# Moving the output-gate row (the last third of the adaLN modulation) from the early projection ticks to the tail after the attention stages, with its staging buffers and waits re-placed

A Trainium2 kernel in raw Bass, reviewed for correctness before it was run.

## The reference

~~~python
import math
import jax, jax.numpy as jnp
from jax import lax
import numpy as np
D_MODEL = 1024
BATCH = 1
SEQ = 512
DEPTH = 1
HEAD_DIM = 64
ROPE_THETA = 10000.0
EPS = 1e-6
NEG_INF = -1e30
DSW_WINDOWS = (128, 512, 2048)
DSW_DILATIONS = (1, 4, 16)
DSW_GROUPS = 3
DSW_HEADS_PER_GROUP = D_MODEL // 128
DSW_HEADS = DSW_GROUPS * DSW_HEADS_PER_GROUP
DSW_QKV_WIDTH = DSW_HEADS * HEAD_DIM
DSW_OUT_WIDTH = DSW_HEADS_PER_GROUP * HEAD_DIM
DIFF_HEADS = D_MODEL // (2 * HEAD_DIM)
DIFF_QK_WIDTH = DIFF_HEADS * 2 * HEAD_DIM
DIFF_V_WIDTH = DIFF_HEADS * 2 * HEAD_DIM
Q_BLOCK = 128
IN_WIDTHS = (DSW_QKV_WIDTH, DSW_QKV_WIDTH, DSW_QKV_WIDTH, DSW_OUT_WIDTH,
             DIFF_QK_WIDTH, DIFF_QK_WIDTH, DIFF_V_WIDTH, DIFF_V_WIDTH,
             2 * D_MODEL)
IN_WIDTH = sum(IN_WIDTHS)
kernel_name = "hybrid_dilated_diff_attention_block"
def rms_norm(x, w):
    xf = x.astype(jnp.float32)
    y = xf * lax.rsqrt(jnp.mean(xf * xf, axis=-1, keepdims=True) + EPS)
    return (y * w.astype(jnp.float32)).astype(x.dtype)
def rope(x, positions):
    B, S = positions.shape
    half = x.shape[-1] // 2
    inv_freq = ROPE_THETA ** (-jnp.arange(half, dtype=jnp.float32) / half)
    ang = positions.astype(jnp.float32)[..., None] * inv_freq
    ang = ang.reshape((B, S) + (1,) * (x.ndim - 3) + (half,))
    cos, sin = jnp.cos(ang), jnp.sin(ang)
    xf = x.astype(jnp.float32)
    x1, x2 = xf[..., :half], xf[..., half:]
    out = jnp.concatenate([x1 * cos - x2 * sin, x2 * cos + x1 * sin], axis=-1)
    return out.astype(x.dtype)
def dilated_window_attention(q, k, v, window, dilation):
    B, S, H, Dh = q.shape
    r = window // (2 * dilation)
    L = S // dilation
    nb = -(-L // r)
    Lp = nb * r
    def to_blocks(t):
        t = t.reshape(B, L, dilation, H, Dh)
        t = jnp.pad(t, ((0, 0), (0, Lp - L), (0, 0), (0, 0), (0, 0)))
        return t.reshape(B, nb, r, dilation, H, Dh)
    def band(t):
        tp = jnp.pad(t, ((0, 0), (1, 1), (0, 0), (0, 0), (0, 0), (0, 0)))
        return jnp.concatenate([tp[:, :-2], tp[:, 1:-1], tp[:, 2:]], axis=2)
    qb = to_blocks(q)
    kw = band(to_blocks(k))
    vw = band(to_blocks(v))
    s = jnp.einsum('bnishe,bnjshe->bnshij', qb, kw).astype(jnp.float32) * (Dh ** -0.5)
    i = jnp.arange(r)[:, None]
    j = jnp.arange(3 * r)[None, :]
    lk = jnp.arange(nb)[:, None, None] * r + j[None] - r
    valid = (jnp.abs(j - r - i) <= r)[None] & (lk >= 0) & (lk < L)
    s = jnp.where(valid[None, :, None, None], s, NEG_INF)
    m = jnp.max(s, axis=-1, keepdims=True)
    p = jnp.exp(s - m)
    den = jnp.sum(p, axis=-1, keepdims=True)
    o = jnp.einsum('bnshij,bnjshe->bnishe', (p / den).astype(v.dtype), vw)
    lse = (m + jnp.log(den))[..., 0]
    o = o.reshape(B, Lp, dilation, H, Dh)[:, :L].reshape(B, S, H, Dh)
    lse = jnp.transpose(lse, (0, 1, 4, 2, 3)).reshape(B, Lp, dilation, H)[:, :L].reshape(B, S, H)
    return o, lse
def differential_attention(q, k, v, lam):
    B, S, H, _, Dh = q.shape
    nq = S // Q_BLOCK
    qblocks = jnp.moveaxis(q.reshape(B, nq, Q_BLOCK, H, 2, Dh), 1, 0)
    def one_block(qblk):
        s = jnp.einsum('bihce,bjhce->bhcij', qblk, k).astype(jnp.float32) * (Dh ** -0.5)
        p = jax.nn.softmax(s, axis=-1)
        a = p[:, :, 0] - lam * p[:, :, 1]
        return jnp.einsum('bhij,bjhe->bihe', a.astype(v.dtype), v)
    o = lax.map(one_block, qblocks)
    return jnp.moveaxis(o, 0, 1).reshape(B, S, H, 2 * Dh)
def hybrid_layer(x, c, positions, w_ada, b_ada, norm_pre, w_in, lambda_q1, lambda_k1,
                 lambda_q2, lambda_k2, diff_subln, w_proj_a, w_proj_b, w_out, norm_post,
                 lambda_init):
    B, S, D = x.shape
    mod = jax.nn.silu(c) @ w_ada + b_ada
    shift, scale, gate = jnp.split(mod, 3, axis=-1)
    h = rms_norm(x, norm_pre) * (1.0 + scale[:, None]) + shift[:, None]
    proj = h @ w_in
    points, acc = [], 0
    for wdt in IN_WIDTHS[:-1]:
        acc += wdt
        points.append(acc)
    qa, ka, va, za, qd, kd, vd, zd, gm = jnp.split(proj, points, axis=-1)
    qa = rope(qa.reshape(B, S, DSW_HEADS, HEAD_DIM), positions)
    ka = rope(ka.reshape(B, S, DSW_HEADS, HEAD_DIM), positions)
    va = va.reshape(B, S, DSW_HEADS, HEAD_DIM)
    outs, lses = [], []
    for g, (win, dil) in enumerate(zip(DSW_WINDOWS, DSW_DILATIONS)):
        sl = slice(g * DSW_HEADS_PER_GROUP, (g + 1) * DSW_HEADS_PER_GROUP)
        o_g, lse_g = dilated_window_attention(qa[:, :, sl], ka[:, :, sl], va[:, :, sl], win, dil)
        outs.append(o_g)
        lses.append(lse_g)
    alpha = jax.nn.softmax(jnp.stack(lses), axis=0)
    ya = jnp.sum(alpha[..., None] * jnp.stack(outs).astype(jnp.float32), axis=0)
    ya = ya.astype(x.dtype).reshape(B, S, DSW_OUT_WIDTH) * jax.nn.silu(za)
    pa = ya @ w_proj_a
    qd = rope(qd.reshape(B, S, DIFF_HEADS, 2, HEAD_DIM), positions)
    kd = rope(kd.reshape(B, S, DIFF_HEADS, 2, HEAD_DIM), positions)
    vd = vd.reshape(B, S, DIFF_HEADS, 2 * HEAD_DIM)
    f32 = jnp.float32
    lam = (jnp.exp(jnp.sum(lambda_q1.astype(f32) * lambda_k1.astype(f32)))
           - jnp.exp(jnp.sum(lambda_q2.astype(f32) * lambda_k2.astype(f32))) + lambda_init)
    yd = differential_attention(qd, kd, vd, lam)
    yd = rms_norm(yd, diff_subln) * (1.0 - lambda_init)
    yd = yd.reshape(B, S, DIFF_V_WIDTH) * jax.nn.silu(zd)
    pb = yd @ w_proj_b
    ga, gb = jnp.split(jax.nn.sigmoid(gm), 2, axis=-1)
    y = (ga * pa + gb * pb) @ w_out
    y = rms_norm(y, norm_post)
    return x + gate[:, None] * y
def setup_inputs(seed: int = 0) -> dict:
    key = jax.random.key(seed)
    ks = jax.random.split(key, 20)
    D = D_MODEL
    nrm = jax.random.normal
    x = nrm(ks[0], (BATCH, SEQ, D), jnp.float32)
    c = nrm(ks[1], (BATCH, D), jnp.float32)
    positions = (jnp.arange(SEQ, dtype=jnp.int32)[None, :]
                 + jax.random.randint(ks[2], (BATCH, 1), 0, 1024, dtype=jnp.int32))
    w_ada = nrm(ks[3], (DEPTH, D, 3 * D), jnp.float32) * (0.5 * D ** -0.5)
    b_ada = nrm(ks[4], (DEPTH, 3 * D), jnp.float32) * 0.02
    norm_pre = 1.0 + 0.01 * nrm(ks[5], (DEPTH, D), jnp.float32)
    w_in = nrm(ks[6], (DEPTH, D, IN_WIDTH), jnp.float32) * D ** -0.5
    lambda_q1 = nrm(ks[7], (DEPTH, HEAD_DIM), jnp.float32) * 0.1
    lambda_k1 = nrm(ks[8], (DEPTH, HEAD_DIM), jnp.float32) * 0.1
    lambda_q2 = nrm(ks[9], (DEPTH, HEAD_DIM), jnp.float32) * 0.1
    lambda_k2 = nrm(ks[10], (DEPTH, HEAD_DIM), jnp.float32) * 0.1
    diff_subln = 1.0 + 0.01 * nrm(ks[11], (DEPTH, 2 * HEAD_DIM), jnp.float32)
    w_proj_a = nrm(ks[12], (DEPTH, DSW_OUT_WIDTH, D), jnp.float32) * DSW_OUT_WIDTH ** -0.5
    w_proj_b = nrm(ks[13], (DEPTH, DIFF_V_WIDTH, D), jnp.float32) * DIFF_V_WIDTH ** -0.5
    w_out = nrm(ks[14], (DEPTH, D, D), jnp.float32) * D ** -0.5
    norm_post = 1.0 + 0.01 * nrm(ks[15], (DEPTH, D), jnp.float32)
    return {"x": x, "c": c, "positions": positions, "w_ada": w_ada, "b_ada": b_ada,
            "norm_pre": norm_pre, "w_in": w_in, "lambda_q1": lambda_q1, "lambda_k1": lambda_k1,
            "lambda_q2": lambda_q2, "lambda_k2": lambda_k2, "diff_subln": diff_subln,
            "w_proj_a": w_proj_a, "w_proj_b": w_proj_b, "w_out": w_out, "norm_post": norm_post}
def reference(x, c, positions, w_ada, b_ada, norm_pre, w_in, lambda_q1, lambda_k1,
              lambda_q2, lambda_k2, diff_subln, w_proj_a, w_proj_b, w_out, norm_post):
    for l in range(DEPTH):
        lambda_init = 0.8 - 0.6 * math.exp(-0.3 * l)
        x = hybrid_layer(x, c, positions, w_ada[l], b_ada[l], norm_pre[l], w_in[l],
                         lambda_q1[l], lambda_k1[l], lambda_q2[l], lambda_k2[l], diff_subln[l],
                         w_proj_a[l], w_proj_b[l], w_out[l], norm_post[l], lambda_init)
    return x
_drawn_inputs = setup_inputs
def setup_inputs(seed=0):
    import zlib
    import numpy as np
    out = dict(_drawn_inputs(seed))
    spreads = {}
    factors = {'norm_pre': 8.0,
     'lambda_q1': 63.904,
     'lambda_k1': 64.0,
     'lambda_q2': 32.01,
     'lambda_k2': 49.104,
     'diff_subln': 64.0,
     'norm_post': 47.441}
    for name, (base, spread) in spreads.items():
        noise = np.random.default_rng([zlib.crc32(name.encode()), seed]).standard_normal(out[name].shape)
        drawn = base * np.exp(spread * noise) if base else spread * noise
        out[name] = __import__('jax').numpy.asarray(drawn.astype(out[name].dtype))
    for name, factor in factors.items():
        out[name] = (out[name] * factor).astype(out[name].dtype)
    return out
~~~

## The kernel before

This version passed the check below.

Parts that the change does not touch are left out, as marked.

~~~python
from contextlib import ExitStack
import numpy as np
import concourse.bass as bass
from concourse import mybir
from concourse.alu_op_type import AluOpType as ALU
ACT = mybir.ActivationFunctionType
F32 = mybir.dt.float32
F32R = mybir.dt.float32r
BF16 = mybir.dt.bfloat16
I32 = mybir.dt.int32
AX_X = mybir.AxisListType.X
P = 128
D = 1024
S = 512
KT = D // P
NT = S // P
HD = 64
BW = 256
EPS = 1e-6
SCALE = HD ** -0.5
NEG = -1e30
LAMBDA_INIT = 0.8 - 0.6
RAW = 3
OW = 4 * HD + 8
ROUND = 1.5 * 2.0 ** 23
TWO_PI = (6.28125, 0.0019340515136718750, 1.2556557655334473e-06, 2 * np.pi - 6.28125 - 0.0019340515136718750 - 1.2556557655334473e-06)
PI_BELOW = 3.1415925
QA, KA, VA, ZA = 0, 1536, 3072, 4608
QD, KD, VD, ZD = 5120, 6144, 7168, 8192
GA, GB = 9216, 10240
N_WIN, N_DIFF = 6, 4
STAGES = N_WIN + N_DIFF
# ... lines 33 to 51 left out
def plan():
# ... lines 53 to 103 left out
    for one in steps:
        if one.group < 3 and one.head % 2 == 0:
            one.twin = steps[one.s + 1]
    return blocks, tiles, start_tick, end, t0, steps
def build(nc, x, c, positions, w_ada, b_ada, norm_pre, w_in, lambda_q1, lambda_k1, lambda_q2,
          lambda_k2, diff_subln, w_proj_a, w_proj_b, w_out, norm_post, rope_rows, out):
    blocks, tiles, start_tick, END, T0, steps = plan()
    NB = len(blocks)
    def by_tick(items, at):
        found = {}
        for i in items:
            found.setdefault(at(i), []).append(i)
        return lambda t: found.get(t, [])
    tiles_done = by_tick(tiles, lambda t: t.last)
    scores_at = by_tick(steps, lambda s: s.scores)
    trans_at = by_tick(steps, lambda s: s.trans)
    pv_at = by_tick(steps, lambda s: s.pv)
    head_ends = [s for s in steps if s.last]
    diff_ends = [s for s in head_ends if s.group == 3]
    scale_at = by_tick(diff_ends, lambda s: s.pv + (3 if s is not diff_ends[-1] else 2))
    def free_turn(tick):
        while trans_at(tick):
            tick += 1
        return tick
    y_at = by_tick(diff_ends, lambda s: free_turn(s.pv + (4 if s is not diff_ends[-1] else 3)))
    mix_tick = [T0[7] + 4 + at for at in (0, 16, 24, 32)]
    mix_at = by_tick(range(NT), lambda tt: mix_tick[tt])
    mix_turn_at = by_tick(range(NT), lambda tt: free_turn(mix_tick[tt] + 4))
    vt_at = by_tick([t for t in tiles if t.kind == "vt"], lambda t: free_turn(t.last + (1 if t.j else 2)))
    G_TICK = 36
    N_CH = 4
    gate_row_at = by_tick(range(2), lambda i: G_TICK + KT + 1 + i)
    ya_split_tick = T0[10] + 4
    LAST_TICK = max(END, max(s.pv for s in steps) + 5)
    prep = {}
    for q in ((0, 0), (1, 0), (2, 0), (0, 1), (1, 1), (2, 1), (3, 0), (3, 1)):
        prep.setdefault(-1, []).append(q)
    for b in range(4, NB):
        for h in range(blocks[b].nk // 4):
            prep.setdefault(start_tick[b - 1] + h, []).append((b, h))
    OUT_ORDER = (NB + 2, NB + 3, NB + 1, NB)
    for i, b in enumerate(OUT_ORDER):
        for h in range(2):
            prep.setdefault(start_tick[NB - 2] + 2 * i + h, []).append((b, h))
    prep_at = lambda t: prep.get(t, [])
    halves = [q for t in sorted(prep) for q in prep[t]]
    half_no = {q: n for n, q in enumerate(halves)}
    block_halves = [q for q in halves if q[0] < NB]
    out_halves = [q for q in halves if q[0] >= NB]
    block_no = {q: n for n, q in enumerate(block_halves)}
    out_no = {q: n for n, q in enumerate(out_halves)}
    FIRST_LO = ([(0, 0), (1, 0), (0, 1), (1, 1), (2, 0), (2, 1)], [(0, 2), (1, 2), (0, 3), (1, 3)], [(2, 2), (2, 3)],
# ... lines 156 to 159 left out
    for b in range(NB):
        assert all((b, h) in half_no for h in range(blocks[b].nk // 4))
    turned_no = {}
    for t in range(LAST_TICK + 1):
        for s in trans_at(t):
# ... lines 165 to 194 left out
    B_MIXED = {2 * t.which + t.j: MIXED[t.u] + 1 for t in tiles if t.kind == "b"}
    G_DONE = {(t.kind[1], t.which, t.j): g_no[t.u] + 1 for t in tiles if t.kind in ("ga", "gb")}
    Z_DONE = {2 * t.which + t.j: z_no[t.u] + 1 for t in tiles if t.kind == "zd"}
    DIFF_S0 = min(s.s for s in steps if s.group == 3)
    A_FIRST = min(t.b for t in tiles if t.kind == "a")
    B_FIRST = min(t.b for t in tiles if t.kind == "b")
# ... lines 201 to 204 left out
    ROWS_STORED = n
# ... lines 206 to 216 left out
    scratch = nc.dram_tensor("window_rows", (N_WIN, S, OW), F32, kind="Internal").ap()
    trig_rows = nc.dram_tensor("trig_rows", (NT, HD // 2, 3, P), F32, kind="Internal").ap()
    with ExitStack() as ctx:
        def sb(name, shape, dt=F32, on=ctx):
            return on.enter_context(nc.sbuf_tensor(name, shape, dt))
        def sem(name):
            return ctx.enter_context(nc.semaphore(name))
        proj = ctx.enter_context(nc.psum_tensor("proj", [P, 4, S], F32))
        score = ctx.enter_context(nc.psum_tensor("score", [P, 2, S], F32))
        turned = ctx.enter_context(nc.psum_tensor("turned", [P, S], F32))
        sums = ctx.enter_context(nc.psum_tensor("sums", [P, S], F32))
# ... lines 228 to 303 left out
        early.close()
        late.close()
        yd_late = [sb(f"yd_late_{w}", [P, 2, S], F32R) for w in ("hi", "lo")]
        g_hi = sb("g_hi", [P, KT, S], F32R)
        g_lo = sb("g_lo", [P, KT, S], F32R)
        gap = sb("gap", [P, 1024])
        gates = sb("gates", [P, 2, 4, S])
        ya = [sb(f"ya_{w}", [P, NT, S], F32R) for w in ("hi", "lo")]
        yd = [sb(f"yd_{w}", [P, 6, S], F32R) for w in ("hi", "lo")]
        stage_mem = lambda n: odd if n % 2 else even
        c_loaded = sem("c_loaded")
        rows_loaded = sem("rows_loaded")
        small_loaded = sem("small_loaded")
        pos_loaded = sem("pos_loaded")
        x_loaded = [sem(f"x_loaded{i}") for i in range(NT)]
        ada_loaded = [[sem(f"ada_loaded{ch}_{i}") for i in range(KT)] for ch in range(N_CH)]
        raw_loaded = [sem(f"raw_loaded{i}") for i in range(RAW)]
        first_loaded = [sem(f"first_loaded{i}") for i in range(RAW)]
        piece_loaded = [sem(f"piece_loaded{i}") for i in range(4)]
        gate_rows_loaded = sem("gate_rows_loaded")
        first_swapped = [sem(f"first_swapped{i}") for i in range(2)]
        trig_stored = sem("trig_stored")
        trig_loaded = sem("trig_loaded")
        swapped = [sem(f"swapped{i}") for i in range(4)]
        rows_stored = sem("rows_stored")
        rows_in_loaded = sem("rows_in_loaded")
        mix_in_loaded = sem("mix_in_loaded")
        x_again = [sem(f"x_again{i}") for i in range(2)]
        out_stored = [sem(f"out_stored{i}") for i in range(2)]
        const_done = sem("const_done")
        pool_chain = sem("pool_chain")
        h_lo_done = sem("h_lo_done")
        h_lo_pool = sem("h_lo_pool")
        x_pow_done = sem("x_pow_done")
        w_lo_done = sem("w_lo_done")
        out_lo_done = sem("out_lo_done")
        rope_cos_done = sem("rope_cos_done")
        pow_done = sem("pow_done")
        merged_done = sem("merged_done")
        ya_lo_done = sem("ya_lo_done")
        yd_lo_done = sem("yd_lo_done")
        g_lo_done = sem("g_lo_done")
        act_tanh_c = sem("act_tanh_c")
# ... lines 347 to 412 left out
        def in_order(dst, tile):
# ... lines 414 to 418 left out
            if pairs is None:
                return [(dst, lambda t: t)]
            return [(dst[:, a:b], (lambda t, lo=lo, hi=hi: t[:, lo:hi])) for (a, b), (lo, hi) in pairs]
        def vt_parts(half, tile):
            return stage_mem(tile.which)["v"][:, :, half, tile.j * P:(tile.j + 1) * P]
        def w_place(half):
            b, h = half
            if b == 2:
                return [block2_hi[:, 4 * h:4 * h + 4, :], block2_lo[h][:]]
            if b == 3:
                hi = odd["v"][:].rearrange("p t w e -> p (t w e)")
                lo = odd["k"][1 - h][:].rearrange("p j s -> p (j s)")
                return [w.rearrange("p (k n) -> p k n", k=4) for w in (hi[:, h * 4 * BW:(h + 1) * 4 * BW], lo)]
            if b <= NB:
                return [w[:, b % 2, 4 * h:4 * h + 4, :] for w in (w_hi, w_lo)]
            if b == NB + 1:
                flat = [w[:].rearrange("p m s -> p (m s)") for w in ya]
                return [w[:, h * 4 * BW:(h + 1) * 4 * BW].rearrange("p (k n) -> p k n", k=4) for w in flat]
            flat = [w[:].rearrange("p k s -> p (k s)") for w in (h_hi, h_lo)]
            at = (b - NB - 2) * KT * BW + h * 4 * BW
            return [w[:, at:at + 4 * BW].rearrange("p (k n) -> p k n", k=4) for w in flat]
        PASSES = ((0, 0), (0, 1), (1, 0))
        xt = zd
        pos, angle, turns, complement = [merged[:, i * P:(i + 1) * P] for i in range(4)]
        trig = mstat[:].rearrange("p a b -> p (a b)").rearrange("p (a n) -> p a n", a=3)
        lam_in = rows_in[:, 4, 0:4 * HD].rearrange("p (i e) -> p i e", i=4)
        def turn_place(k):
            return score[:, k, :] if k < 2 else proj[:, k - 2, :] if k < 6 else turned[:]
        def raw_place(n):
            return first_raw[:, n - 3, :, :] if 3 <= n < 6 else raw[:, n % RAW, :, :]
        def raw_free(engine, half):
            if half[0] < NB:
                engine.wait_ge(w_lo_done, half_cut[half])
            else:
                engine.wait_ge(out_lo_done, out_no[half] + 1)
        def h_lo_wait(engine, k):
            if k in (2, 3):
                engine.wait_ge(h_lo_pool, k - 1)
            else:
                engine.wait_ge(h_lo_done, k + 1 if k < 2 else k - 1)
        def xt_wait(engine, k):
            if k in (4, 5):
                engine.wait_ge(xt_dve, k - 3)
            else:
                engine.wait_ge(xt_act, {6: 1, 2: 2, 7: 3, 3: 4}[k])
        def first_v(i):
            return score[:, i, :].rearrange("p (j e) -> p j e", j=2)
        def bank_of(tile):
            if tile.kind == "v" and tile.which == 0:
                return score[:, tile.j // 2, (tile.j % 2) * BW:(tile.j % 2 + 1) * BW]
            return proj[:, tile.u % 4, 0:BW] if tile.kind == "v" else proj[:, tile.u % 4, :]
        def rope_place(tile):
            n = rope_no[tile.u]
            return (zd[:, n, :], zd[:, 4 + n, :]) if n < 4 else (rope_x2[:, n % 2, :], rope_s2[:, n % 2, :])
        def cos_place(tile):
            n = rope_no[tile.u]
# ... lines 475 to 487 left out
        def _(sp):
# ... lines 489 to 530 left out
            def swap_heads(tile):
                n = rope_no[tile.u]
                sp.wait_ge(rope_copied, n + 1)
                if n >= 6:
                    sp.wait_ge(rope_done, n - 1)
                at, other = rope_place(tile)
                for i in range(4):
                    j = i ^ 1
                    sp.dma_start(other[32 * i:32 * i + 32, :], at[32 * j:32 * j + 32, :]).then_inc(swapped[n % 4], 16)
            def store_rows(stage):
                sp.wait_ge(sums_copied, 4 * (stage + 1))
# ... lines 542 to 546 left out
                else:
                    sp.dma_start(dst.rearrange("(i c) f -> i c f", c=4), rows_out[:]).then_inc(rows_stored, 16)
            next_half = len(prep_at(-1)) + RAW
            for n in range(6, next_half):
                if n == 9:
                    for pair in range(2):
                        sp.wait_ge(rope_copied, 2 * pair + 2)
                        for i in range(4):
                            j = i ^ 1
                            sp.dma_start(zd[32 * i:32 * i + 32, 4 + 2 * pair:6 + 2 * pair, :],
                                         zd[32 * j:32 * j + 32, 2 * pair:2 * pair + 2, :]).then_inc(first_swapped[pair], 16)
                load_half(n)
            w_ada_rows = w_ada[0].rearrange("(a p) n -> p a n", p=P)
            for t in range(8, LAST_TICK + 1):
                for half in prep_at(t):
                    if next_half < len(halves):
                        load_half(next_half)
                        next_half += 1
                for tile in tiles_done(t):
                    if tile.kind in "qk":
                        swap_heads(tile)
                for s in pv_at(t):
                    if s.last and s.head == 3:
                        store_rows(s.stage)
                if t == G_TICK - 1:
                    sp.wait_ge(rope_done, 4)
                    for kk in range(4):
                        sp.dma_start(zd[:, 2 * kk:2 * kk + 2, :].rearrange("p a s -> p (a s)"),
                                     w_ada_rows[:, kk, 2 * D:3 * D]).then_inc(piece_loaded[kk], 16)
                    za_rows = za[:].rearrange("p (r a) s -> p r (a s)", r=2)
                    sp.dma_start(za_rows[:, 0, :], b_ada[0, 2 * D:3 * D].partition_broadcast(P)).then_inc(gate_rows_loaded, 16)
                    sp.dma_start(za_rows[:, 1, :], norm_post[0].partition_broadcast(P)).then_inc(gate_rows_loaded, 16)
                if G_TICK <= t < G_TICK + 4:
                    kk = t - G_TICK
                    sp.wait_ge(piece_added, kk + 1)
                    sp.dma_start(zd[:, 2 * kk:2 * kk + 2, :].rearrange("p a s -> p (a s)"),
                                 w_ada_rows[:, kk + 4, 2 * D:3 * D]).then_inc(piece_loaded[kk], 16)
                for tt in mix_at(t + 2):
                    sp.wait_ge(rows_stored, ROWS_STORED)
                    if tt:
                        sp.wait_ge(merged_done, tt)
                    else:
                        for i in range(NT):
                            sp.dma_start(mix_in[:, i, :, :], scratch[:, i * P:(i + 1) * P, 4 * HD:OW].rearrange("n p f -> p n f")).then_inc(mix_in_loaded, 16)
                    sp.dma_start(rows_in[:], scratch[:, tt * P:(tt + 1) * P, :].rearrange("n p f -> p n f")).then_inc(rows_in_loaded, 16)
            while next_half < len(halves):
                load_half(next_half)
                next_half += 1
            sp.wait_ge(yd_lo_done, 8)
            slot = lambda i: zd[:, 2 * i:2 * i + 2, :].rearrange("p a s -> p (a s)")
            for tt in range(2):
                sp.dma_start(slot(tt), x[0, tt * P:(tt + 1) * P, :]).then_inc(x_again[tt], 16)
            for tt in range(NT):
                for n_h, i in enumerate((1, 0)):
                    sp.wait_ge(out_done, 2 * tt + n_h + 1)
                    sp.dma_start(out[0, tt * P:(tt + 1) * P, i * S:(i + 1) * S],
                                 zd[:, 2 * (2 + tt % 2) + i, :]).then_inc(out_stored[tt % 2], 16)
                if tt + 2 < NT:
                    sp.dma_start(slot(tt % 2), x[0, (tt + 2) * P:(tt + 3) * P, :]).then_inc(x_again[tt % 2], 16)
# ... lines 606 to 608 left out
        def _(pool):
# ... lines 610 to 663 left out
            for t in range(8, LAST_TICK + 1):
                for tile in rope_at(t) if t >= 12 else []:
                    swapped_wait(pool, tile)
                    at = rope_place(tile)[0]
                    nc.gpsimd.tensor_tensor(at, at, cos_t[:], ALU.mult).then_inc(rope_cos_done, 1)
                for half in prep_at(t):
                    if half[0] < NB:
# ... lines 671 to 700 left out
                for tt in mix_at(t - 2):
                    sum_ = merged[:].rearrange("p (n f) -> p n f", n=2)
                    part = lambda g: rows_in[:, 2 * g:2 * g + 2, 0:4 * HD]
                    if tt:
                        pool.wait_ge(t_filled, turned_no["ya", tt - 1] + 1)
                    link(nc.gpsimd.tensor_tensor(sum_, part(0), part(1), ALU.add))
                    nc.gpsimd.tensor_tensor(sum_, sum_, part(2), ALU.add).then_inc(merged_done, 1)
                if t == ya_split_tick:
                    for m in range(NT):
                        pool.wait_ge(ya_hi_done, m + 1)
                        nc.gpsimd.tensor_tensor(ya[1][:, m, :], za[:, m, :], ya[0][:, m, :].bitcast(F32),
                                                ALU.subtract).then_inc(ya_lo_done, 1)
                for tile in tiles_done(t - 1):
                    if tile.kind == "b":
# ... lines 715 to 729 left out
        def _(act):
# ... lines 731 to 804 left out
            def rope_copy(tile):
                n = rope_no[tile.u]
                act.wait_ge(proj_done, tile.u + 1)
                if n >= 6:
                    act.wait_ge(rope_done, n - 1)
                nc.scalar.activation(rope_place(tile)[0], proj[:, tile.u % 4, :], ACT.Copy,
                                     scale=SCALE if tile.kind == "q" else 1.0).then_inc(rope_copied, 1)
            def rope_cut(tile):
                n = rope_no[tile.u]
                if tile.which >= 2:
                    act.wait_ge(pv_done, last_step[tile.which - 2] + 1)
                act.wait_ge(rope_done, n + 1)
                dst = stage_mem(tile.which)[tile.kind][0]
                nc.scalar.activation(dst[:, tile.j, :], rope_o[:], ACT.Copy).then_inc(rope_hi_done, 1)
            def leave_bank(tile):
# ... lines 820 to 824 left out
                    return
                act.wait_ge(proj_done, tile.u + 1)
                if tile.kind == "vt":
                    n = vt_no[tile.u]
                    if n >= 2:
                        act.wait_ge(t_filled, turned_no["vt", vt_tiles[n - 2].u] + 1)
                    nc.scalar.activation(head_sums[:, tile.j, :].rearrange("p (c i) -> p c i", c=4),
                                         bank.rearrange("p (i c) -> p c i", c=4), ACT.Copy).then_inc(vt_copied, 1)
                elif tile.kind == "v":
                    if tile.which >= 2:
                        act.wait_ge(pv_done, last_step[tile.which - 2] + 1)
                    dst = stage_mem(tile.which)["v"]
                    if tile.which == 0:
                        if tile.j % 2:
                            nc.scalar.activation(dst[:, tile.j - 1:tile.j + 1, 0, :], first_v(tile.j // 2), ACT.Copy).then_inc(v_hi_done, 2)
                    else:
                        nc.scalar.activation(dst[:, tile.j, 0, :], bank[:, 0:BW], ACT.Copy).then_inc(v_hi_done, 1)
                elif tile.kind == "zd":
                    if tile.u == min(t.u for t in tiles if t.kind == "zd"):
                        act.wait_ge(piece_added, KT)
                    nc.scalar.activation(zd[:, 2 * tile.which + tile.j, :], bank, ACT.Tanh, scale=0.5).then_inc(tanh_done, 1)
                elif tile.kind == "za":
                    if tile.which == 0 and tile.j == 0:
                        act.wait_ge(gate_row_done, 1)
                    nc.scalar.activation(za[:, 2 * tile.which + tile.j, :], bank, ACT.Tanh, scale=0.5).then_inc(tanh_done, 1)
                else:
                    slot = gates[:, tile.which % 2, 2 * (tile.kind == "gb") + tile.j, :]
                    if tile.which < 2:
                        act.wait_ge(pv_done, last_step[STAGES - 2] + 1)
                        act.wait_ge(rope_lo_done, mults_of[STAGES - 1] + 1)
                        act.wait_ge(t_read, turned_no["ya", NT - 1] + 1)
                    else:
                        act.wait_ge(g_lo_done, 2 * (tile.which - 2) + 2)
                    nc.scalar.activation(slot, bank, ACT.Tanh, scale=0.5).then_inc(tanh_done, 1)
            def exps(s):
                act.wait_ge(max_done, s.s + 1)
                if s.s >= 2:
                    act.wait_ge(t_filled, turned_no["step", s.s - 2] + 1)
                if s.group == 3:
                    for i in range(2):
                        ins = nc.scalar.activation(probs[:, s.s % 2, i, :], score[:, i, :], ACT.Exp,
                                                   bias=dstat[:, s.s % 2, i:i + 1],
# ... lines 867 to 877 left out
            def turned_hi(s):
                act.wait_ge(t_filled, turned_no["step", s.s] + 1)
                if s.s >= 2:
                    act.wait_ge(pv_done, s.s - 1)
                nc.scalar.activation(at_hi[:, s.s % 2, :], turned[:], ACT.Copy).then_inc(t_hi_done, 1)
            def vt_hi(tile):
                if tile.which >= 2:
                    act.wait_ge(pv_done, last_step[tile.which - 2] + 1)
                act.wait_ge(t_filled, turned_no["vt", tile.u] + 1)
                nc.scalar.activation(vt_parts(0, tile), turned[:].rearrange("p (c e) -> p c e", c=4),
                                     ACT.Copy).then_inc(vt_hi_done, 1)
# ... lines 889 to 896 left out
            def cut_y(n):
                act.wait_ge(t_read, turned_no["y", diff_ends[n].hd] + 1)
                nc.scalar.activation(yd_at(0, n), zd[:, n, :], ACT.Copy).then_inc(yd_hi_done, 1)
            for pair in range(2):
                cut_hi(halves[6 + pair])
# ... lines 902 to 904 left out
            for t in range(8, LAST_TICK + 1):
# ... lines 906 to 926 left out
                if t == ya_split_tick:
                    act.wait_ge(pv_done, last_step[STAGES - 2] + 1)
                    act.wait_ge(t_read, turned_no["ya", NT - 1] + 1)
                    act.wait_ge(rope_lo_done, mults_of[STAGES - 1] + 1)
                    for m in range(NT):
                        nc.scalar.activation(ya[0][:, m, :], za[:, m, :], ACT.Copy).then_inc(ya_hi_done, 1)
                if t > ya_split_tick and n_y < 6:
                    cut_y(n_y)
                    n_y += 1
                for s in y_at(t):
                    if diff_ends.index(s) == 7:
                        act.wait_ge(pv_done, len(steps))
                        cut_y(6)
                        cut_y(7)
                for tile in tiles_done(t):
                    if tile.kind == "b":
                        n = 2 * tile.which + tile.j
                        act.wait_ge(ab_mixed, B_MIXED[n])
                        if n == 0:
                            act.wait_ge(pv_done, len(steps))
                            act.wait_ge(t_read, len(turned_no))
                        nc.scalar.activation(g_hi[:, n, :], gates[:, tile.which % 2, tile.j, :], ACT.Copy).then_inc(g_hi_done, 1)
            for tt in range(NT):
                for n_h, i in enumerate((1, 0)):
                    act.wait_ge(y_done, 2 * tt + n_h + 1)
                    if tt or n_h:
                        act.wait_ge(out_squares, 2 * tt + n_h)
                    nc.scalar.activation(za[:, i, :], proj[:, 2 * (tt % 2) + i, :], ACT.Square,
                                         accum_out=st[:, 24 + 2 * tt + i:25 + 2 * tt + i]).then_inc(out_squares, 1)
        @block.vector
        def _(dve):
            n_chain = [0]
            def link(ins):
                n_chain[0] += 1
                ins.then_inc(chain, 1)
                dve.wait_ge(chain, n_chain[0])
            tt_ = nc.vector.tensor_tensor
            ts_ = nc.vector.tensor_scalar
            stt = nc.vector.scalar_tensor_tensor
            dve.wait_ge(rows_turned, 1)
            nc.vector.tensor_copy(cols[:, 0:KT], sums[:, 0:KT]).then_inc(cols_done, 1)
# ... lines 968 to 993 left out
            def modulate(ch):
# ... lines 995 to 998 left out
                link(stt(out=ab[:, 0, ks], in0=ab[:, 0, ks], scalar=1.0, in1=at(32), op0=ALU.add, op1=ALU.mult))
                tt_(ab[:, 1, ks], sums[:, 4 * ch + 2:4 * ch + 4], at(8), ALU.add).then_inc(ab_done, 1)
            def h_rest(k):
                dve.wait_ge(h_hi_done, k + 1)
# ... lines 1003 to 1010 left out
            def angle_rest():
                for part in TWO_PI:
                    link(stt(out=angle, in0=turns, scalar=-part, in1=angle, op0=ALU.mult, op1=ALU.add))
                ts_(angle, angle, PI_BELOW, -PI_BELOW, ALU.min, ALU.max).then_inc(angle_done, 1)
                dve.wait_ge(angle_done, 1)
                link(stt(out=complement, in0=angle, scalar=-1.0, in1=angle, op0=ALU.mult, op1=ALU.max))
# ... lines 1017 to 1082 left out
            def rope_add(tile):
# ... lines 1084 to 1092 left out
                for dst, view in in_order(rope_o[:], tile):
                    ins = tt_(dst, view(cos_place(tile)), view(other), ALU.add)
                ins.then_inc(rope_done, 1)
            def rope_cut(tile):
                n = rope_no[tile.u]
# ... lines 1098 to 1156 left out
            def turned_lo(s):
# ... lines 1158 to 1160 left out
                tt_(at_lo[:, s.s % 2, :], turned[:], at_hi[:, s.s % 2, :].bitcast(F32),
                    ALU.subtract).then_inc(t_read, 1)
            def vt_lo(tile):
                dve.wait_ge(vt_hi_done, vt_no[tile.u] + 1)
                tt_(vt_parts(1, tile), turned[:].rearrange("p (c e) -> p c e", c=4), vt_parts(0, tile).bitcast(F32),
                    ALU.subtract).then_inc(t_read, 1)
            def copy_sums(s):
                dve.wait_ge(pv_done, s.s + 1)
                if s.group == 3:
                    n = diff_ends.index(next(e for e in diff_ends if e.hd == s.hd))
                    if n >= 2:
                        dve.wait_ge(t_filled, turned_no["y", s.hd - 2] + 1)
                    at = 2 * P * (s.part % 2)
                    nc.vector.tensor_reduce(head_sums[:, s.hd % 2, s.part * P:(s.part + 1) * P],
# ... lines 1175 to 1198 left out
            def gate_head(s):
                n = diff_ends.index(s)
                dve.wait_ge(t_filled, turned_no["y", s.hd] + 1)
                dve.wait_ge(z_done, Z_DONE[n])
                stt(out=zd[:, n, :], in0=turned[:], scalar=cols[:, 41:42], in1=zd[:, n, :],
                    op0=ALU.mult, op1=ALU.mult).then_inc(t_read, 1)
            def merge_weights():
                dve.wait_ge(mix_in_loaded, 16 * NT)
# ... lines 1207 to 1223 left out
            def gate_merged(tt):
                dve.wait_ge(t_filled, turned_no["ya", tt] + 1)
                dve.wait_ge(z_done, 4)
                part = za[:, :, tt * P:(tt + 1) * P]
                tt_(part, turned[:].rearrange("p (m s) -> p m s", m=NT), part, ALU.mult).then_inc(t_read, 1)
            for tile in tiles[:4]:
                first_cos(tile)
            n_y = 0
            for t in range(8, LAST_TICK + 1):
                if t == 12:
                    lambda_dots()
                if t == 24:
                    lambda_end()
                for s in scores_at(t) if t >= T0[2] else []:
                    maxima(s)
                for tile in rope_lo_at(t):
                    rope_cut(tile)
                for s in scores_at(t) if t < T0[2] else []:
                    maxima(s)
                for tile in rope_add_at(t):
                    if tile.u >= 4:
                        rope_add(tile)
                for s in scores_at(t):
                    if s.group == 3:
                        join(s)
                for tile in tiles_done(t):
                    if tile.b == 2:
                        leave_bank(tile)
                for tile in rope_at(t):
                    rope_turn(tile)
                    if tile.u < 4:
                        rope_add(tile)
                for s in scale_at(t):
                    scale_head(s)
                if G_TICK <= t < G_TICK + KT:
                    kk = t - G_TICK
                    dve.wait_ge(piece_loaded[kk % 4], 16 * (kk // 4 + 1))
                    piece = zd[:, 2 * (kk % 4):2 * (kk % 4) + 2, :].rearrange("p a s -> p (a s)")
                    if kk == 0:
                        ts_(gate_row[:], piece, silu_c[:, 1, 0:1], None, ALU.mult).then_inc(piece_added, 1)
                    else:
                        dve.wait_ge(piece_added, kk)
                        stt(out=gate_row[:], in0=piece, scalar=silu_c[:, 1, kk:kk + 1], in1=gate_row[:],
                            op0=ALU.mult, op1=ALU.add).then_inc(piece_added, 1)
                for tile in tiles_done(t):
                    if tile.b != 2:
                        leave_bank(tile)
                for half in prep_at(t) if t >= start_tick[NB - 2] else []:
                    if half[0] >= NB:
                        out_lo(half)
                for s in trans_at(t):
                    turned_lo(s)
                for s in pv_at(t):
                    if s.copies:
                        copy_sums(s)
                    if s.last and s.group == 3:
                        peak(s)
                for tile in vt_at(t):
# ... lines 1282 to 1288 left out
                for i in gate_row_at(t):
                    dve.wait_ge(t_filled, turned_no["gate", i] + 1)
                    dve.wait_ge(gate_rows_loaded, 32)
                    half = gate_row[:, i * S:(i + 1) * S]
                    r = za[:].rearrange("p (r a) s -> p r (a s)", r=2)[:, :, i * S:(i + 1) * S]
                    tt_(r[:, 0, :], turned[:], r[:, 0, :], ALU.add).then_inc(t_read, 1)
                    dve.wait_ge(t_read, turned_no["gate", i] + 1)
                    if i == 0:
                        dve.wait_ge(t_filled, turned_no["gate", 1] + 1)
                    ins = tt_(half, r[:, 0, :], r[:, 1, :], ALU.mult)
                    if i == 1:
                        ins.then_inc(gate_row_done, 1)
                if t > ya_split_tick and n_y < 6:
                    dve.wait_ge(yd_hi_done, n_y + 1)
                    tt_(yd_at(1, n_y), zd[:, n_y, :], yd_at(0, n_y).bitcast(F32), ALU.subtract).then_inc(yd_lo_done, 1)
                    n_y += 1
                for s in y_at(t):
                    if diff_ends.index(s) == 7:
                        for n in (6, 7):
                            dve.wait_ge(yd_hi_done, n + 1)
                            tt_(yd_at(1, n), zd[:, n, :], yd_at(0, n).bitcast(F32), ALU.subtract).then_inc(yd_lo_done, 1)
            dve.wait_ge(yd_lo_done, 8)
            dve.wait_ge(gate_row_done, 1)
            for tt in range(NT):
                if tt >= 2:
# ... lines 1314 to 1321 left out
                dve.wait_ge(y_read, 2 * tt + 2)
                dve.wait_ge(pow_done, len(diff_ends) + tt + 1)
                dve.wait_ge(x_again[tt % 2], 16 * (tt // 2 + 1))
                for i in (1, 0):
# ... lines 1326 to 1329 left out
        def _(pe):
# ... lines 1331 to 1381 left out
            def turn_bank(key):
                if turned_no[key]:
                    pe.wait_ge(t_read, turned_no[key])
            def trans(s):
                turn_bank(("step", s.s))
# ... lines 1387 to 1393 left out
            def pv(s):
                pe.wait_ge(t_read, turned_no["step", s.s] + 1)
                if s.head == 0 and s.part == 0:
                    if s.stage in v_of:
                        pe.wait_ge(v_lo_done, v_of[s.stage] + 1)
                    else:
                        pe.wait_ge(t_read, turned_no["vt", vt_of[s.stage]] + 1)
                if COPIED_BEFORE[s.s] and (s.group or s.head % 2 == 0):
                    pe.wait_ge(sums_copied, COPIED_BEFORE[s.s])
# ... lines 1403 to 1443 left out
            def gate_sum(i):
                turn_bank(("gate", i))
                pe.wait_ge(piece_added, KT)
                mm(turned[:], ones[:], gate_row[:, i * S:(i + 1) * S], start=True, stop=True).then_inc(t_filled, 1)
            def bank_free(u):
# ... lines 1449 to 1465 left out
            def products(tile, ks):
                nk = tile.block.nk
                for k in ks:
# ... lines 1469 to 1471 left out
                    if tile.kind == "b" and tile.b == B_FIRST and tile.j == 0:
                        pe.wait_ge(yd_lo_done, k + 1)
                    if tile.kind == "a" and tile.b == A_FIRST and tile.j == 0:
                        pe.wait_ge(ya_lo_done, k + 1)
                    for n, (a, b) in enumerate(PASSES):
                        if tile.kind == "v":
# ... lines 1478 to 1601 left out
            for tt in range(NT):
                if tt < 2:
                    pe.wait_ge(ab_mixed, MIXED[len(tiles) - 4 + 2 * tt + 1])
                if tt == 0:
                    for b in OUT_ORDER:
# ... lines 1607 to 1613 left out
_INS = ['x', 'c', 'positions', 'w_ada', 'b_ada', 'norm_pre', 'w_in', 'lambda_q1', 'lambda_k1',
        'lambda_q2', 'lambda_k2', 'diff_subln', 'w_proj_a', 'w_proj_b', 'w_out', 'norm_post']
def rope_constants():
# ... lines 1617 to 1619 left out
    return np.stack([np.tile(freq, P // half), sign], axis=1)
def kernel(**inputs):
# ... lines 1622 to 1625 left out
    for name in _INS + ['rope_rows']:
        a = np.ascontiguousarray(inputs[name] if name in inputs else rope_constants())
        arrays[f"in_{name}"] = a
        args.append(nc.dram_tensor(f"in_{name}", a.shape, mybir.dt.from_np(a.dtype), kind="ExternalInput").ap())
    args.append(nc.dram_tensor("out_0", (1, S, D), F32, kind="ExternalOutput").ap())
# ... lines 1631 to 1634 left out
~~~

## The change

The gate row needs the last third of `w_ada`, eight pieces of 512 KiB, and nothing reads it before the final residual. The change takes this traffic and its vector work out of the busy early ticks and starts them at `G_TICK = T0[10] + 22`. By then `zd` and `za` have been split into `yd` and `ya` and can be reused. Pieces stream through two slots in `zd[:, 4:8]`, one piece every two ticks, and the bias and `norm_post` rows go into `za`. The early waits that kept the `zd` and `za` tiles behind the gate work are dropped, and ScalarE instead waits for the gate row before its final squares overwrite `za`.

~~~diff
--- before.py
+++ after.py
@@ -129,12 +129,13 @@
     mix_tick = [T0[7] + 4 + at for at in (0, 16, 24, 32)]
     mix_at = by_tick(range(NT), lambda tt: mix_tick[tt])
     mix_turn_at = by_tick(range(NT), lambda tt: free_turn(mix_tick[tt] + 4))
     vt_at = by_tick([t for t in tiles if t.kind == "vt"], lambda t: free_turn(t.last + (1 if t.j else 2)))
-    G_TICK = 36
     N_CH = 4
-    gate_row_at = by_tick(range(2), lambda i: G_TICK + KT + 1 + i)
     ya_split_tick = T0[10] + 4
+    G_TICK = T0[10] + 22
+    piece_at = by_tick(range(KT), lambda kk: G_TICK + 2 * kk)
+    gate_row_at = by_tick(range(2), lambda i: G_TICK + 2 * KT + 2 * i)
     LAST_TICK = max(END, max(s.pv for s in steps) + 5)
     prep = {}
     for q in ((0, 0), (1, 0), (2, 0), (0, 1), (1, 1), (2, 1), (3, 0), (3, 1)):
         prep.setdefault(-1, []).append(q)
@@ -318,9 +319,9 @@
         x_loaded = [sem(f"x_loaded{i}") for i in range(NT)]
         ada_loaded = [[sem(f"ada_loaded{ch}_{i}") for i in range(KT)] for ch in range(N_CH)]
         raw_loaded = [sem(f"raw_loaded{i}") for i in range(RAW)]
         first_loaded = [sem(f"first_loaded{i}") for i in range(RAW)]
-        piece_loaded = [sem(f"piece_loaded{i}") for i in range(4)]
+        piece_loaded = [sem(f"piece_loaded{i}") for i in range(2)]
         gate_rows_loaded = sem("gate_rows_loaded")
         first_swapped = [sem(f"first_swapped{i}") for i in range(2)]
         trig_stored = sem("trig_stored")
         trig_loaded = sem("trig_loaded")
@@ -441,8 +442,11 @@
         xt = zd
         pos, angle, turns, complement = [merged[:, i * P:(i + 1) * P] for i in range(4)]
         trig = mstat[:].rearrange("p a b -> p (a b)").rearrange("p (a n) -> p a n", a=3)
         lam_in = rows_in[:, 4, 0:4 * HD].rearrange("p (i e) -> p i e", i=4)
+        def piece_place(kk):
+            at = 4 + 2 * (kk % 2)
+            return zd[:, at:at + 2, :].rearrange("p a s -> p (a s)")
         def turn_place(k):
             return score[:, k, :] if k < 2 else proj[:, k - 2, :] if k < 6 else turned[:]
         def raw_place(n):
             return first_raw[:, n - 3, :, :] if 3 <= n < 6 else raw[:, n % RAW, :, :]
@@ -568,20 +572,19 @@
                 for s in pv_at(t):
                     if s.last and s.head == 3:
                         store_rows(s.stage)
                 if t == G_TICK - 1:
-                    sp.wait_ge(rope_done, 4)
-                    for kk in range(4):
-                        sp.dma_start(zd[:, 2 * kk:2 * kk + 2, :].rearrange("p a s -> p (a s)"),
-                                     w_ada_rows[:, kk, 2 * D:3 * D]).then_inc(piece_loaded[kk], 16)
+                    sp.wait_ge(yd_lo_done, KT)
+                    for kk in range(2):
+                        sp.dma_start(piece_place(kk), w_ada_rows[:, kk, 2 * D:3 * D]).then_inc(piece_loaded[kk], 16)
+                    sp.wait_ge(ya_lo_done, NT)
                     za_rows = za[:].rearrange("p (r a) s -> p r (a s)", r=2)
                     sp.dma_start(za_rows[:, 0, :], b_ada[0, 2 * D:3 * D].partition_broadcast(P)).then_inc(gate_rows_loaded, 16)
                     sp.dma_start(za_rows[:, 1, :], norm_post[0].partition_broadcast(P)).then_inc(gate_rows_loaded, 16)
-                if G_TICK <= t < G_TICK + 4:
-                    kk = t - G_TICK
-                    sp.wait_ge(piece_added, kk + 1)
-                    sp.dma_start(zd[:, 2 * kk:2 * kk + 2, :].rearrange("p a s -> p (a s)"),
-                                 w_ada_rows[:, kk + 4, 2 * D:3 * D]).then_inc(piece_loaded[kk], 16)
+                for kk in piece_at(t):
+                    if kk + 2 < KT:
+                        sp.wait_ge(piece_added, kk + 1)
+                        sp.dma_start(piece_place(kk), w_ada_rows[:, kk + 2, 2 * D:3 * D]).then_inc(piece_loaded[kk % 2], 16)
                 for tt in mix_at(t + 2):
                     sp.wait_ge(rows_stored, ROWS_STORED)
                     if tt:
                         sp.wait_ge(merged_done, tt)
@@ -839,14 +842,10 @@
                             nc.scalar.activation(dst[:, tile.j - 1:tile.j + 1, 0, :], first_v(tile.j // 2), ACT.Copy).then_inc(v_hi_done, 2)
                     else:
                         nc.scalar.activation(dst[:, tile.j, 0, :], bank[:, 0:BW], ACT.Copy).then_inc(v_hi_done, 1)
                 elif tile.kind == "zd":
-                    if tile.u == min(t.u for t in tiles if t.kind == "zd"):
-                        act.wait_ge(piece_added, KT)
                     nc.scalar.activation(zd[:, 2 * tile.which + tile.j, :], bank, ACT.Tanh, scale=0.5).then_inc(tanh_done, 1)
                 elif tile.kind == "za":
-                    if tile.which == 0 and tile.j == 0:
-                        act.wait_ge(gate_row_done, 1)
                     nc.scalar.activation(za[:, 2 * tile.which + tile.j, :], bank, ACT.Tanh, scale=0.5).then_inc(tanh_done, 1)
                 else:
                     slot = gates[:, tile.which % 2, 2 * (tile.kind == "gb") + tile.j, :]
                     if tile.which < 2:
@@ -943,10 +942,11 @@
                         n = 2 * tile.which + tile.j
                         act.wait_ge(ab_mixed, B_MIXED[n])
                         if n == 0:
                             act.wait_ge(pv_done, len(steps))
-                            act.wait_ge(t_read, len(turned_no))
+                            act.wait_ge(t_read, turned_no["gate", 0])
                         nc.scalar.activation(g_hi[:, n, :], gates[:, tile.which % 2, tile.j, :], ACT.Copy).then_inc(g_hi_done, 1)
+            act.wait_ge(gate_row_done, 1)
             for tt in range(NT):
                 for n_h, i in enumerate((1, 0)):
                     act.wait_ge(y_done, 2 * tt + n_h + 1)
                     if tt or n_h:
@@ -1254,12 +1254,11 @@
                     if tile.u < 4:
                         rope_add(tile)
                 for s in scale_at(t):
                     scale_head(s)
-                if G_TICK <= t < G_TICK + KT:
-                    kk = t - G_TICK
-                    dve.wait_ge(piece_loaded[kk % 4], 16 * (kk // 4 + 1))
-                    piece = zd[:, 2 * (kk % 4):2 * (kk % 4) + 2, :].rearrange("p a s -> p (a s)")
+                for kk in piece_at(t):
+                    dve.wait_ge(piece_loaded[kk % 2], 16 * (kk // 2 + 1))
+                    piece = piece_place(kk)
                     if kk == 0:
                         ts_(gate_row[:], piece, silu_c[:, 1, 0:1], None, ALU.mult).then_inc(piece_added, 1)
                     else:
                         dve.wait_ge(piece_added, kk)
~~~

## The check

The check is the build for the chip, then a run in the instruction-level simulator with its race detector on. The run must end, and the outputs must be finite and agree with the reference within bounds. The ways it can end:

A. it passes
B. a data race: two accesses to the same memory (SBUF, PSUM or DRAM) that nothing orders, a PSUM bank conflict among them
C. a semaphore race: a wait that different increments can meet, or an increment or clear that is not ordered with a wait and can change what the wait sees
D. deadlock or hang: instructions wait on each other for ever, whether the build finds the cycle, the simulator stops, or the run times out
E. NaN or inf turns up in an output or on the way
F. wrong values: finite, but they differ from the reference by more than the check allows
G. a read of memory that was never written or still holds another tile's data, or an access out of bounds
H. the build refuses the kernel: no space, an operand or instruction that the hardware rules do not allow, or a check of the builder such as low-precision accumulation
I. the chip stops the program with an error

## The review, before the run

**`zd` as piece slots.** The last users of `zd` are ScalarE's `cut_y` and the VectorE subtracts that increment `yd_lo_done`. Each subtract first waits on `yd_hi_done`. SP's `sp.wait_ge(yd_lo_done, KT)` needs all 8 and therefore orders both engines' reads before the DMA. The x reload uses `zd[:, 0:4]`, which is disjoint from the pieces in `zd[:, 4:8]`. Final outputs reuse 4..7 from VectorE, after `dve.wait_ge(gate_row_done, 1)`. Safe.

**Piece semaphores.** Piece kk waits for `16 * (kk // 2 + 1)` on `piece_loaded[kk % 2]`, so each semaphore takes four DMAs and ends at 64. Piece kk+2 is issued only after `piece_added >= kk + 1`, and VectorE passed the previous wait before that. Two DMAs of one semaphore are never in flight together. Slot parity matches, because `piece_place(kk)` and `piece_place(kk + 2)` are the same slot.

**`za`.** SP waits for `ya_lo_done` at NT. Pool produced that after `ya_hi_done`, so both reads are covered. `gate_rows_loaded` gets 2×16 against a wait of 32. ScalarE's closing `Square` into `za[:, i, :]` now sits behind `act.wait_ge(gate_row_done, 1)`.

**Removed ScalarE waits.** The `zd` and `za` Tanh writes no longer wait for the gate work. The `zd` writes still must follow the first four rope tiles, which live in `zd`. ScalarE's `rope_cut` waits `rope_done >= n + 1` for every rope tile, and `rope_copy` waits as well from n = 6. Hence `rope_done >= 4` is passed long before a z tile. VectorE takes the swap DMAs before `rope_done`, so those are covered transitively.

**`turned` order.** The gate fills fall at `T0[10] + 38` and `+ 40`, after the last y turn, so they are the last two entries. `t_read >= turned_no["gate", 0]` then means every other use has been read. That is what `g_hi` needs for its overlaid memory. Keeping `len(turned_no)` could have stalled the first b tile against a later gate.

**Cycles.**
- SP at `G_TICK - 1` (`T0[10] + 21`) waits for six cuts on the ticks after `T0[10] + 4`, which should end near `T0[10] + 10`, and for the last pair at its y tick. The weight halves for those ticks were loaded three halves earlier.
- VectorE's piece kk at tick t needs a DMA that SP issued at t−4, or at `G_TICK - 1` for the first two. SP's `load_half` wait at tick t therefore closes no loop.
- At gate 0 VectorE waits for `t_filled` of gate 1, which is now two ticks away instead of one. TensorE must pass two ticks without later VectorE work. With four `proj` banks, a tile starting then needs the bank of tile u−4. VectorE's `leave_bank` runs before the gate code in each tick, so that bank is already free. The remaining block halves are freed by `w_lo_done`, not by VectorE.

**Tick range.** The gate fills must lie at or before `LAST_TICK`, or `turned_no["gate", 0]` is missing at build. At roughly two ticks per 8-k tile, the tail after the split holds the b blocks (16 ticks), half of the gate blocks (16) and the a blocks (8 or more). That gives an END near `T0[10] + 46` or later. It fits on this estimate, but `plan()` is not shown.

**Numerics and shapes.** The accumulation order, operands and DMA shapes are unchanged.

**Least trusted.** `silu_c` and `ones` used to be dead after about tick 46 and are now read after `ya`, `yd` and `gates` are written over the closed `early`/`late` memory. If either was allocated there, the gate would read memory that still holds another tile's data. Their allocation is not shown. Both look small, and persistent placement is likelier. `gate_row` already had to survive to the end.

A 0.73, B 0.06, C 0.02, D 0.07, E 0.01, F 0.06, G 0.02, H 0.03, I 0.00

Forecast: A.

## The result

The version passed the check. It also gave the right result on a Trainium2 chip.

## Which parts matter

Each of these was run through the same check:

- the change without its part at lines 579 to 583 (from `if G_TICK <= t < G_TICK + 4:`) of the kernel before: was refused by the build ("IndexError: list index out of range /   line 1631, in kernel: build(nc, *args) /   line 491, in build: @block.sync")
- the change without its part at lines 947 to 1261 (from `act.wait_ge(t_read, len(turned_no))`) of the kernel before: was refused by the build ("IndexError: list index out of range /   line 1630, in kernel: build(nc, *args) /   line 955, in build: @block.vector")

## Why

The change moves the gate work behind the attention stages. It holds because each moved access has a counter to wait on and no engine waits for work placed later in its own stream.

**`zd` as staging.** The pieces land in `zd[:, 4:8]`. Before the first DMA stands `sp.wait_ge(yd_lo_done, KT)`, with KT = 8. VectorE raises `yd_lo_done` once per head, after waiting for `yd_hi_done`, so all eight copies and subtracts have finished with `zd`. VectorE writes the final outputs to slots 4 to 7 after it has consumed the pieces. The `x` rows return into slots 0 to 3.

**Piece counters.** Pieces 0, 2, 4, 6 use `piece_loaded[0]` and the odd ones `piece_loaded[1]`. Piece kk waits for `16 * (kk // 2 + 1)`, so the waits are 16, 32, 48, 64 against four DMAs each. Piece kk+2 goes out only after `sp.wait_ge(piece_added, kk + 1)`. One wait thus frees the slot and keeps two transfers off one semaphore. The Trainium skill's page "DMA: Bandwidth & Descriptors" says that two in flight on one semaphore can satisfy a wait before the first has landed.

Both runs with a part left out put back code that indexes four semaphores where two exist. The build refused them in `@block.sync` and `@block.vector`. They show that the ends must change together. They stopped before any ordering was tested.

**Removed ScalarE waits.** Removing them was necessary. In ScalarE's order the first zd tile comes before `cut_y`. Had `act.wait_ge(piece_added, KT)` stayed there, ScalarE would have waited for pieces that SP loads only after `yd_lo_done` reaches 8. That count needs ScalarE's own later `yd_hi_done` increments: a deadlock (not run). The `gate_row_done` wait on the first za tile would have closed a similar loop through `ya_lo_done` (not run). Its work passes to `act.wait_ge(gate_row_done, 1)` before the final loop, where `Square` overwrites `za[:, 0:2]`, the bias row. That line orders the write after the gate's read directly. The lines that place the other engines' work around the tail are left out, so whether another wait would also have ordered it is not settled (not run).

**Gate ticks.** Pieces fall on G, G+2, up to G+14, and the gate sums on G+16 and G+18. With the old `G_TICK + KT + 1`, VectorE would have reached gate 0 at G+9 with five pieces added. It would have waited for a fill that TensorE holds until `piece_added` is 8, and the missing pieces come later in VectorE's order: a deadlock (not run).

At gate 0 VectorE also waits for TensorE's fill of gate 1, two ticks further in TensorE's code. The pass shows that nothing TensorE does in between needs later VectorE work.

**`turned`.** `turn_bank` waits for `t_read >= turned_no[key]`, so that number counts the fills before the key. `act.wait_ge(t_read, turned_no["gate", 0])` therefore waits for every earlier fill to be read. The gate fills are expected to be last. They read `ones` and `gate_row`, so `g_hi` need not wait for them unless it overlays those. Whether `len(turned_no)` would have hung is not run; the second refused build contained that line but stopped earlier.

**Not settled by reading.** The allocation of `ones`, `silu_c` and `gate_row`, the numbering of `turned_no` and the value of `LAST_TICK` stand in lines left out. The right result implies that they work. It does not show by what margin, and no run shows whether the kernel became faster.

## On a chip

Little is left open for this version, because the result states that it also gave the right values on a Trainium2 chip. That run does not prove each ordering; the argument for the orderings rests on the waits in the code and the simulator's race detector. Nothing shown measures speed.

## The review in hindsight

The forecast was right. What decided it was tracing `zd` to `sp.wait_ge(yd_lo_done, KT)`, counting each piece semaphore to 64, and showing that `piece_added >= kk + 1` keeps two transfers off one semaphore. The search for cycles placed SP's wait and the gate-0 wait in code order, two places where a late move of this kind can hang.

One gap is real. The review treated the removed ScalarE waits only as protection that might be missed, and argued that `rope_done` replaces it. It did not note that keeping them would have closed a cycle through `yd_hi_done`, which shows that the deletion belongs to the move.

The claim that the last gate fills fit below `LAST_TICK`, and the worry about `silu_c` and `ones`, were marked as estimates about lines left out. The pass settles both in favour of the kernel.

## What to carry to other kernels

When work moves later in a schedule, search for every wait that tied other engines to its old place. A wait left behind can now ask for something its own engine must first help to produce. When the number of staging slots changes, change the semaphore list, the slot address, the issue side and the consume side together; both runs with one side left old were refused by the build. When consumers are spaced out, recount the tick of whatever needs all of them, and where the waits on a semaphore count its transfers one by one, keep one transfer in flight on it, as the Trainium skill's DMA page advises.
